# A change to a kernel

A Trainium2 kernel in raw Bass. Each change is traced through the code before it is run; then its result is given, and at the end why.

## The inputs

From the reference program:

~~~python
D_MODEL = 1024
BATCH = 1
SEQ = 512
DEPTH = 1
FOX_HEADS = 4
FOX_HEAD_DIM = D_MODEL // 16
RET_HEADS = 4
RET_HEAD_DIM = D_MODEL // 16
GDN_HEADS = 4
GDN_HEAD_DIM = D_MODEL // 8
FOX_WIDTH = FOX_HEADS * FOX_HEAD_DIM
RET_WIDTH = RET_HEADS * RET_HEAD_DIM
GDN_WIDTH = GDN_HEADS * GDN_HEAD_DIM
D_MIX = FOX_WIDTH + RET_WIDTH + GDN_WIDTH
Q_BLOCK = 128
RET_CHUNK = 128
GDN_CHUNK = 64
CONV_WIDTH = 4
RET_ANGLE_BASE = 10000.0
N_GROUPS = 4
EXPERTS_PER_GROUP = 8
TOP_K_EXPERTS = 2
EXPERT_FF = D_MODEL // 4
NORM_EPS = 1e-6
IN_SPLITS = (FOX_WIDTH, FOX_WIDTH, FOX_WIDTH, FOX_HEADS,
             RET_WIDTH, RET_WIDTH, RET_WIDTH, RET_WIDTH,
             GDN_WIDTH, GDN_WIDTH, GDN_WIDTH, GDN_WIDTH, GDN_HEADS, GDN_HEADS)
D_IN = sum(IN_SPLITS)
kernel_name = "hybrid_fox_retnet_gdn_hmoe"
F32 = jnp.float32
~~~

The reference program's inputs, by name, type and shape:

~~~text
x: float32 [1, 512, 1024]
norm1_w: float32 [1, 1024]
w_in: float32 [1, 1024, 3852]
fox_forget_bias: float32 [1, 4]
gdn_conv_w: float32 [1, 4, 1536]
gdn_a_log: float32 [1, 4]
gdn_dt_bias: float32 [1, 4]
gdn_norm_w: float32 [1, 128]
w_out: float32 [1, 1024, 1024]
norm2_w: float32 [1, 1024]
router_group_w: float32 [1, 1024, 4]
router_group_b: float32 [1, 4]
router_expert_w: float32 [1, 1024, 32]
router_expert_b: float32 [1, 4, 8]
expert_w1: float32 [1, 4, 8, 1024, 256]
expert_w3: float32 [1, 4, 8, 1024, 256]
expert_w2: float32 [1, 4, 8, 256, 1024]
final_norm_w: float32 [1024]
~~~

## The kernel

This version passes the check below. Parts that the changes do not touch are left out, as marked.

~~~python
from contextlib import ExitStack
import math
import numpy as np
import concourse.bass as bass
from concourse import mybir
F32 = mybir.dt.float32
F32R = mybir.dt.float32r
BF16 = mybir.dt.bfloat16
I32 = mybir.dt.int32
U32 = mybir.dt.uint32
ACT = mybir.ActivationFunctionType
ALU = mybir.AluOpType
AX_X = mybir.AxisListType.X
P = 128
D = 1024
S = 512
T = S // P
KC = D // P
HK = KC // 2
NH = 4
# ... lines 21 to 23 left out
NG = 4
EG = 8
NE = NG * EG
FF = 256
CAP = 64
PAIRS = NE // 2
NEG = -1e30
LEVELS = 6
HB = P // 2
# ... lines 33 to 44 left out
OUTB = [(0, 512), (512, 256), (768, 256)]
# ... lines 46 to 53 left out
for _g, (_n, _i, _parts, _, _, _, _kind) in enumerate(GRANULES):
    _at += _i < _parts - 1
    PART_DONE[_g] = _at if _i < _parts - 1 else ("y", _n, (T if _kind == "n" else 2) - 1)
# ... lines 57 to 86 left out
PW = [S - j * P for j in range(T)]
POFF = [sum(PW[:j]) for j in range(T)]
def tensor_orders():
# ... lines 90 to 140 left out
    b += [("hT", c) for c in range(4)] + [("lg",)] + [("hT", c) for c in range(4, KC)] + [("hTl",), ("rank",)]
# ... lines 142 to 144 left out
for _base, _order in ((0, ORDER_A), (4, ORDER_B)):
    _uses, _at, _held = [0] * 4, 0, None
    for _name in _order:
# ... lines 148 to 150 left out
        BANK[_name] = (_base + _b, _uses[_b])
        _uses[_b] += 1
        if _name == ("lg",):
            _held = _b
# ... lines 155 to 162 stand in the diff
NCONST = _at
RING = 4096
NSTAY = CONST["tri"][0]
def constant_table():
    c = np.zeros((P, NCONST), np.float32)
    def put(name, v):
        a, n = CONST[name]
# ... lines 170 to 172 left out
    put("tri", row <= col)
    put("rankm", row < col)
    put("ident", row == col)
    put("strict", row < col)
    put("ones", np.ones((P, P)))
    bits = np.concatenate([np.where(col > row, NEG, 0.0), row == col], 1).astype(np.float32).view(np.uint32) >> 16
    put("negmask", bits.astype(np.uint16).view(np.float32))
    blk = row // HB * HB + np.arange(HB)[None, :]
    put("nM1", -((row % 2 == 0) & (blk == row + 1)).astype(np.float32))
    put("id64", row == blk)
# ... lines 183 to 187 left out
    dm = []
    for h in range(NH):
        rel = np.arange(S)[None, :] - row
        dm.append(np.where(rel >= 0, np.exp(np.maximum(rel, 0) * math.log1p(-(2.0 ** (-5 - h)))), 0.0) * HD ** -0.5)
    put("dm", np.stack(dm, 1))
# ... lines 193 to 198 left out
    put("iota", np.tile(np.arange(CAP).reshape(4, 16).T.ravel(), (P, 1)))
    put("tok1", pos + 1)
    put("thr", np.tile(np.arange(8) * CAP, (P, 1)))
    put("desc", np.tile(NE - np.arange(NE), (P, 1)))
    put("gdesc", np.tile(NG - np.arange(NG), (P, 1)))
    put("eps", np.full((P, 1), EPS))
    put("eps128", np.full((P, 1), EPS * P))
    return c
def build(nc, consts, x, n1w, w_in, foxb, convw, alog, dtb, gnw, w_out, n2w, rgw, rgb, rew, reb,
          ew1, ew3, ew2, fnw, out):
    KB = 1024
    BASE = RING + 128
    C0 = 1056
# ... lines 212 to 219 left out
    R3 = R4 + 20 * KB
    with ExitStack() as ctx:
        def at(name, shape, offset, dt=F32):
            return nc.alloc_sbuf_tensor_at(name, shape, dt, offset=BASE + offset)
        def sem(name):
            return ctx.enter_context(nc.semaphore(name))
        arena = ctx.enter_context(nc.sbuf_tensor("arena", [P, (229344 - BASE) // 4 - 16], F32))
        CT = at("CT", [P, NCONST], C0)
        def const(name, *dims):
            a, n = CONST[name]
            v = CT[:, a:a + n]
            return v if not dims else v.rearrange(dims[0], **dims[1])
        tri, ident, strict = const("tri"), const("ident"), const("strict")
        maskb = const("negmask").bitcast(BF16)
        ones, eps = const("ones"), const("eps")
        nM = const("nM", "p (l n) -> p l n", dict(l=LEVELS - 1))
        id64 = const("id64")
        dm = const("dm", "p (h n) -> p h n", dict(h=NH))
# ... lines 238 to 240 left out
        assert C0 + NCONST * 4 <= R1
# ... lines 242 to 244 left out
        PRB = at("PRB", [P, NG + NE], q0 + 128)
        PCW = at("PCW", [P, 4, 12], q0 + 288)
        PGN = at("PGN", [P, P], q0 + 480)
        assert q0 + 480 + 512 <= C0
        hHi = at("hHi", [P, KC, S], R1, F32R)
        hLo = at("hLo", [P, KC, S], R1 + 16 * KB, F32R)
# ... lines 251 to 255 left out
        assert 3 * gsz <= 16 * KB
        assert 7 * gsz <= 29 * KB
        X0 = at("X0", [P, T, D], RM)
        mix = at("mix", [P, T, D], RM)
# ... lines 260 to 283 left out
        def pair(name, slot):
            return [at(f"{name}{i}", [P, NH, P], R4 + (slot * 2 + i) * 2 * KB) for i in range(2)]
# ... lines 286 to 289 left out
        def compact(a, n):
            return a.rearrange("p h n -> p (h n)")[:, n * NH * HB:(n + 1) * NH * HB].rearrange("p (h n) -> p h n", h=NH)
        Xc, Uc, Yc = [compact(a, 0) for a in Xm], [compact(a, 1) for a in Xm], [compact(a, 0) for a in Ym]
        UP, DN = slice(0, HB), slice(HB, P)
        rqT = at("rqT", [P, 2, S], R4)
        rkT = at("rkT", [P, 2, S], R4 + 4 * KB)
        retP = [at("retP0", [P, sum(PW)], R4 + 8 * KB), at("retP1", [P, sum(PW)], R1 + 8 * KB)]
        oretT = [at(f"oretT{i}", [P, S], R4 + (13 + 2 * i) * KB) for i in range(2)]
        St = at("St", [P, NH, P], R4 + 18 * KB)
        qT = at("qT", [P, NH, S], R3)
        kT = at("kT", [P, NH, S], R3 + 8 * KB)
        vb = at("vb", [P, T, NH, P], R3 + 16 * KB)
        kbg = at("kbg", [P, T, NH, P], R3 + 24 * KB)
        ktail = at("ktail", [P, T, NH, P], R3 + 32 * KB)
        gsq = [at(f"gsq{t}", [P, NH, P], R3 + (8 + 2 * t) * KB) for t in range(T)]
        sm0 = -(-(R2 + 7 * gsz) // 32) * 32
        keep = at("keep", [P, 136], sm0)
        assert sm0 + 544 <= RM
# ... lines 308 to 324 left out
        pb = [ctx.enter_context(nc.psum_tensor(f"bank{i}", [P, 512], F32)) for i in range(8)]
        full = [sem(f"full{i}") for i in range(8)]
        free = [sem(f"free{i}") for i in range(8)]
        s_const = sem("s_const"); s_const2 = sem("s_const2"); s_n1 = sem("s_n1"); s_cw = sem("s_cw"); s_par = sem("s_par")
        s_x = [sem(f"s_x{t}") for t in range(T)]
        raw_full = [sem(f"raw_full{i}") for i in range(3)]
        whi_done = sem("whi_done"); wlo_done = sem("wlo_done"); half_used = sem("half_used")
        ssx_done = sem("ssx_done"); xn_done = sem("xn_done"); hhi_done = sem("hhi_done")
        act_self = sem("act_self"); dve_self = sem("dve_self"); pool_self = sem("pool_self")
        tap0_done = sem("tap0_done"); silu_done = sem("silu_done")
        z_in = sem("z_in"); gexp_in = sem("gexp_in"); gexp_done = sem("gexp_done"); gates_done = sem("gates_done")
        cum_done = sem("cum_done"); rows_done = sem("rows_done"); cexp_done = sem("cexp_done")
        vb_done = sem("vb_done"); s_bw = sem("s_bw"); s_cB = sem("s_cB"); s_gB = [sem(f"s_gB{t}") for t in range(T)]; xe_done = sem("xe_done")
        sq_done = sem("sq_done"); root_done = sem("root_done"); ss_read = sem("ss_read"); kt_done = sem("kt_done")
        d_raw = sem("d_raw"); d_exp = sem("d_exp"); ds_ready = sem("ds_ready")
        di_ready = sem("di_ready"); qg_ready = sem("qg_ready")
        uinit = sem("uinit")
        y_copied = sem("y_copied")
        rot_done = sem("rot_done")
        sx_ready = sem("sx_ready"); pe_ready = sem("pe_ready"); pf_ready = sem("pf_ready"); foxh_done = sem("foxh_done"); gsq_read = sem("gsq_read"); scores_read = sem("scores_read")
        zg_done = sem("zg_done"); sqr_done = sem("sqr_done"); ssr_done = sem("ssr_done"); rtr_done = sem("rtr_done")
        mixr_done = sem("mixr_done"); mixg_done = sem("mixg_done"); rk_done = sem("rk_done"); silu2_done = sem("silu2_done"); s_x2 = sem("s_x2in")
        s_out = sem("s_out")
        def psum(name):
            return pb[BANK[name][0]]
# ... lines 350 to 357 left out
        def vb4(name, r=slice(0, P)):
            return psum(name)[r, 0:NH * HB].rearrange("p (h n) -> p h n", h=NH)
# ... lines 360 to 369 left out
        x2 = at("x2", [P, T, D], R3)
        W1_AT = [125 * KB, 93 * KB, 29 * KB, R3]
        W3_AT = [141 * KB, 109 * KB, 45 * KB, 13 * KB]
        W2_AT = [157 * KB, 77 * KB, 61 * KB]
        x2T = at("x2T", [P, KC, S], R3 + 16 * KB)
        sqj = at("sqj", [P, 256], R3 + 32 * KB)
        rtA = at("rtA", [P, 1024], R3 + 32 * KB)
        rtB = at("rtB", [P, 1024], R3 + 36 * KB)
        fnr = at("fnr", [KC, P], 177 * KB)
        rw = at("rw", [P, KC, NG + NE], R3 + 40 * KB)
        n2p = at("n2p", [P, KC], R3 + 40 * KB + KC * (NG + NE) * 4)
# ... lines 381 to 397 stand in the diff
        tok_i = [at(f"tok{i}", [P, 1], ix0 + 32 * (i + 4), I32) for i in range(3)]
        dsts = at("dsts", [P, PAIRS], ix0 + 224, I32)
        assert ix0 + 224 + 16 * PAIRS <= 229344 - BASE
        TG = at("TG", [P, T, PAIRS, 4], R3 + 38 * KB)
        slot = at("slot", [P, PAIRS, 3], ix0 + 224 + 4 * PAIRS)
        Mb = at("Mb", [P, T * NE], R3 + 39 * KB, BF16)
        rankb = at("rankb", [P, P], R3 + 39 * KB + 256, BF16)
        onesb = at("onesb", [P, P], R3 + 39 * KB + 512, BF16)
        yt = [at(f"yt{i}", [P, 2, D], W1_AT[2] + 8 * KB * i) for i in range(T)]
        jk = at("jk", [P, D], W1_AT[0])
        selT = at("selT", [P, S], W1_AT[0] + 4 * KB)
        zt = at("zt", [P, D], R3 + 32 * KB)
        rv4 = lambda a, n, w: (rtA if n == 0 else rtB)[:, a:a + T * w].rearrange("p (t n) -> p t n", t=T)
        Wt, rank, oh1, oh2, LG = rv4(0, 0, NE), rv4(128, 0, NE), rv4(256, 0, NE), rv4(384, 0, NE), rv4(512, 0, NG + NE)
# ... lines 412 to 416 left out
        npi = at("npi", [P, 1], R3 + 32 * KB + 4 * 736, I32)
        ml, t32, ge = rv4(0, 1, NE), rv4(128, 1, NE), rv4(384, 1, NG)
        us = rv4(956, 0, PAIRS)
        goh, gd, t8 = rv4(760, 0, NG), rv4(940, 0, NG), rtA[:, 724:732]
        m1, m2, e1, mg = rv4(776, 0, NG), rv4(792, 0, NG), rv4(808, 0, NG), rv4(824, 0, NG)
        cbd = nc.dram_tensor("cbd", [2, NH * T, P], F32, kind="Internal")
        h2d = nc.dram_tensor("h2d", [S, D], F32, kind="Internal")
# ... lines 424 to 430 stand in the diff
        rexp_in = sem("rexp_in"); rexp_done = sem("rexp_done")
        m_done = sem("m_done"); route_done = sem("route_done")
# ... lines 433 to 439 stand in the diff
        oyA = sem("oyA"); oyB = sem("oyB"); scattered = [sem(f"scattered{i}") for i in range(2)]; s_fn = sem("s_fn")
        s_y = [sem(f"s_y{t}") for t in range(T)]
        s_zero = sem("s_zero"); zero_set = sem("zero_set"); gw_ready = sem("gw_ready"); tok_ready = sem("tok_ready"); rows_half = sem("rows_half"); first_half = sem("first_half"); w3_half = sem("w3_half"); fn_full = sem("fn_full"); w1_half = sem("w1_half")
        selt_full = sem("selt_full"); last_full = sem("last_full"); yy_done = sem("yy_done")
        FNB = (1, 2)
        LAST = [(0, 3), (4, 7), (5, 6), (0, 3)]
        acc_done = sem("acc_done")
# ... lines 447 to 452 stand in the diff
            n = e.value_load(npi[0:1, 0:1], min_val=1, max_val=S // CAP)
            with e.Fori(0, n) as p:
                for u in range(PAIRS):
                    unit(p, u)
# ... lines 457 to 464 left out
        def _(sp):
# ... lines 466 to 468 left out
            sp.dma_start(CT[:, 0:NSTAY], consts[:, 0:NSTAY]).then_inc(s_const, 16)
            sp.dma_start(n1b[:, :], n1w[0:1, :].broadcast_to([P, D])).then_inc(s_n1, 16)
# ... lines 471 to 484 left out
            sp.dma_start(CT[:, NSTAY:], consts[:, NSTAY:]).then_inc(s_const2, 16)
            for dst, src in ((PDT[:, :], dtb[0:1, :].broadcast_to([P, 4])),
                             (PAL[:, :], alog[0:1, :].broadcast_to([P, 4])),
                             (PFB[:, :], foxb[0:1, :].broadcast_to([P, 4])),
                             (PRB[:, 0:NG], rgb[0:1, :].broadcast_to([P, NG])),
                             (PRB[:, NG:], reb.rearrange("a g e -> a (g e)").broadcast_to([P, NE])),
# ... lines 491 to 517 left out
                if 4 <= g < 12:
                    sp.dma_start(yd.ap().rearrange("(a p) d -> a p d", p=P)[g - 4], zt[:, :]).then_inc(s_zero, 16)
            def residual(t):
                sp.dma_start(x2[:, t, :], x[0, t * P:(t + 1) * P, :]).then_inc(s_x2, 16)
            def load_w1(u):
# ... lines 523 to 536 stand in the diff
            wait_full(sp, ("fO", NFOX - 1))
            load_w1(0)
            load_w3(0)
            granule(GR_IN + 4)
            sp.wait_ge(mixg_done, NH)
            sp.dma_start(n2p[:, :], n2w[0].rearrange("(c p) -> p c", p=P),
                         allow_slow_non_contiguous=True).then_inc(s_rw, 16)
            sp.dma_start(rw[:, :, 0:NG], rgw[0].rearrange("(c p) g -> p c g", p=P)).then_inc(s_rw, 16)
            sp.dma_start(rw[:, :, NG:], rew[0].rearrange("(c p) g -> p c g", p=P)).then_inc(s_rw, 16)
            granule(GR_IN + 5)
            granule(GR_IN + 6)
            granule(GR_IN + 7)
            wait_read(sp, ("mT", MT[-1]))
            load_w1(1)
            load_w3(1)
# ... lines 552 to 558 stand in the diff
                    wait_read(sp, ("y", NIN + n, t))
                cs = slice(OUTB[n][0], sum(OUTB[n]))
                sp.dma_start(h2d.ap().rearrange("(t p) d -> p t d", p=P)[:, :, cs], x2[:, :, cs]).then_inc(s_h2d, 16)
# ... lines 562 to 568 stand in the diff
            wait_read(sp, ("hT", KC - 2))
            wait_read(sp, ("hT", KC - 1))
            sp.wait_ge(rows_half, 1)
            sp.dma_start(w1[3][:, 0, :], w1v[3][:, 0, :]).then_inc(w1_half, 16)
            sp.wait_ge(xt_full, 2)
            sp.dma_start(w1[3][:, 1, :], w1v[3][:, 1, :]).then_inc(w1_full[3], 16)
            sp.dma_start(fnr[:, :], fnw.rearrange("(c p) -> c p", p=P)).then_inc(s_fn, 16)
            sp.wait_ge(route_done, 1)
            n = sp.value_load(npi[0:1, 0:1], min_val=1, max_val=S // CAP)
            with sp.Fori(0, n) as p:
                for u in range(PAIRS - 3):
                    U = p * PAIRS + u
                    if u < 4:
                        sp.wait_ge(gate_full, U + 2)
                        load_w1(u + 4)
# ... lines 584 to 590 stand in the diff
                            load_w3(u + 4)
                        else:
                            h = slice(0, HK * FF)
                            sp.dma_start(w3[3][:, :, h], w3v[PAIRS - 1][:, :, h]).then_inc(w3_half, 16)
                            h = slice(HK * FF, KC * FF)
                            sp.dma_start(w3[3][:, :, h], w3v[PAIRS - 1][:, :, h]).then_inc(w3_full[3], 16)
                with sp.If(p + 1 < n):
                    sp.wait_ge(slots_freed, p * PAIRS + PAIRS + 3)
# ... lines 599 to 606 stand in the diff
            for t in range(T):
                sp.dma_start(yt[t][:, :, :], yd.ap().rearrange("(k t p) d -> t p k d", k=2, p=P)[t]).then_inc(s_y[t], 16)
            for t in range(T):
                for i in range(2):
                    sp.wait_ge(fin_done, 2 * t + i + 1)
                    cs = slice(i * 512, (i + 1) * 512)
                    sp.dma_start(outv[t][:, cs], yt[t][:, 1, cs]).then_inc(s_out, 16)
            sp.wait_ge(s_out, 32 * T)
        @block.tensor
        def _(pe):
            order = {0: list(ORDER_A), 1: list(ORDER_B)}
            def begin(name):
                b, n = BANK[name]
                assert order[b // 4].pop(0) == name, name
                if n:
                    pe.wait_ge(free[b], n)
                return pb[b]
# ... lines 624 to 663 left out
            def blocks(name, f, parts=(UP, DN)):
                ps = begin(name)
                for h in range(NH):
                    for r in parts:
                        m = f(h, r, ps[r, h * HB:(h + 1) * HB])
# ... lines 669 to 671 left out
            def task(k):
                if k[0] == "vt":
                    h = k[1]
                    pe.wait_ge(silu_done, h + 1)
                    four(k, lambda t, o: pe.transpose(o, vS[h % 2][:, t * P:(t + 1) * P], ident))
                elif k[0] == "gcum":
                    pe.wait_ge(gates_done, 1)
                    ps = begin(k)
                    mm(ps[:, 0:16], tri, gg)
                    mm(ps[:, 16:32], ones, gg)
                    pe.matmul(ps[:, 32:48], tri, lf, start=True, stop=False)
                    pe.matmul(ps[:, 32:48], ones, lfc, start=False, stop=True)
                    mm(ps[0:16, 64:192], gg, tri)
                    pe.matmul(ps[0:16, 192:320], lf, tri, start=True, stop=False)
                    end(pe.matmul(ps[0:16, 192:320], lfc, ones, start=False, stop=True), k)
                elif k[0] == "ss":
                    ps = begin(k)
                    for h in range(NH):
                        pe.wait_ge(sq_done, NH * k[1] + h + 1)
                        m = mm(ps[32 * h:32 * h + 32, :], ones[:, 0:32], nrm[NH * k[1] + h][:, :])
                    end(m, k)
                elif k[0] == "ssT":
                    wait_read(pe, ("ss", k[1]))
                    four(k, lambda t, o: pe.transpose(o, sst[:, t * P:(t + 1) * P], ident))
                elif k[0] == "kt":
                    h = k[1]
                    four(k, lambda t, o: pe.transpose(o, kT[:, h, t * P:(t + 1) * P], ident))
                elif k[0] == "prep":
# ... lines 700 to 702 left out
                    four(("bB", t), lambda h, o: mm(o, br[:, 4 * t + h:4 * t + h + 1].broadcast_to([P, P]), ident))
# ... lines 704 to 901 left out
            for t in range(T):
# ... lines 903 to 905 left out
                if t < T - 1:
                    pe.matmul(ps[:, (t + 1) * NE:T * NE], onesb[:, :],
                              Mb[:, t * NE:(t + 1) * NE].unsqueeze(1).broadcast_to([P, T - 1 - t, NE]),
                              start=False, stop=False, skip_group_check=True)
            for t in range(T):
                m = pe.matmul(ps[:, T * NE:(T + 1) * NE], onesb[:, :], Mb[:, t * NE:(t + 1) * NE], start=False,
# ... lines 912 to 914 left out
            def first_rows(tiles):
                for t in tiles:
                    for c in range(KC):
                        m = pe.matmul(pb[1 + c // 4][:, (c % 4) * P:(c % 4 + 1) * P], x2[:, t, c * P:(c + 1) * P],
                                      sel[:, t, :, :], start=(t == 0 and c % 4 == 0), stop=(t == T - 1), skip_group_check=True)
                return m
            def columns(rows, q, at, a, b):
                for t in range(T):
                    m = pe.matmul(pb[0][:, at + a:at + b], rows[:, t, :, :], TG[:, t, q:q + 1, a:b], start=(t == 0), stop=(t == T - 1),
# ... lines 924 to 929 left out
            def turn(U, s, use):
                pe.wait_ge(gathered[s], use * 16 + 16)
                pe.wait_ge(xt_ready, 2 * U + 2)
                for c in range(KC):
                    m = pe.transpose(pb[1 + c // 4][:, (c % 4) * P:(c % 4 + 1) * P], xg[s][:, c * P:(c + 1) * P], ident)
                m.then_inc(xt_full, 1)
            def start(p):
                if isinstance(p, int):
# ... lines 938 to 942 left out
                    columns(sel1, 1, 4, 0, 1).then_inc(idx_full, 1)
# ... lines 944 to 947 left out
                    columns(sel1, 1, 4, 1, 4).then_inc(idx_full, 1)
# ... lines 949 to 952 left out
            def norm_rows(chunks):
                for c in chunks:
                    m = pe.matmul(pb[FNB[c // HK]][:, (c % HK) * P:(c % HK + 1) * P],
                                  ident[0:KC, c:c + 1].broadcast_to([KC, P]), fnr[:, :], start=True, stop=True,
                                  skip_group_check=True)
                return m
            def unit(p, u):
# ... lines 960 to 967 left out
                for c in range(KC):
                    for e in range(2):
                        r = slice(e * CAP, (e + 1) * CAP)
                        m = pe.matmul(pb[3][r, 0:FF], xT[:, c, r], w1[u % 4][:, e, c * FF:(c + 1) * FF],
                                      start=(c == 0), stop=(c == KC - 1), skip_group_check=True)
# ... lines 973 to 975 left out
                if u == PAIRS - 1:
                    pe.wait_ge(idx_ready, U + 2)
                    for t in range(T):
                        m = pe.transpose(pb[0][:, t * P:(t + 1) * P], sel[:, t, :, :].rearrange("p a n -> p (a n)"), ident)
                    m.then_inc(selt_full, 1)
                    pe.wait_ge(s_fn, 16)
# ... lines 982 to 987 left out
                for c in range(KC):
                    if u == PAIRS - 1 and c == HK:
                        pe.wait_ge(w3_full[3], (p * 4 + 3) * 16 + 16)
                    for e in range(2):
                        r = slice(e * CAP, (e + 1) * CAP)
                        m = pe.matmul(pb[7][r, 0:FF], xT[:, c, r], w3[u % 4][:, e, c * FF:(c + 1) * FF],
                                      start=(c == 0), stop=(c == KC - 1), skip_group_check=True)
# ... lines 995 to 997 left out
                if u + 1 < PAIRS:
                    turn(U + 1, (u + 1) % 3, third(p, u + 1))
                pe.wait_ge(hid_ready, U + 2)
                pe.wait_ge(ht_ready, U + 1)
                for c in range(2):
                    m = pe.transpose(pb[4][:, c * P:(c + 1) * P], hid[:, c, :], ident)
                m.then_inc(ht_full, 1)
                if u == PAIRS - 1:
                    norm_rows(range(6, KC)).then_inc(fn_full, 1)
# ... lines 1007 to 1013 stand in the diff
                    for c in range(2):
# ... lines 1015 to 1021 stand in the diff
            for t in range(T):
                for i, b in enumerate(LAST[t]):
                    if t == 0:
# ... lines 1025 to 1031 stand in the diff
            if g >= 2:
                used = PART_DONE[g - 2]
                if isinstance(used, int):
                    e.wait_ge(half_used, used)
                else:
# ... lines 1037 to 1039 left out
        def _(act):
# ... lines 1041 to 1048 left out
            def squares(t):
# ... lines 1050 to 1053 left out
                act.activation(ssx[:, t:t + 1], ssx[:, t:t + 1], ACT.Sqrt, scale=1.0 / D, bias=eps).then_inc(ssx_done, 1)
# ... lines 1055 to 1062 left out
            release(act.activation(PCW[:, :, :].rearrange("p k b -> p (k b)"), pb[BANK[("par",)][0]][:, 0:48], ACT.Copy), ("par",))
# ... lines 1064 to 1072 left out
            def evac(n):
                kind, what, _, w = GROUPS[n]
                if kind == "n":
                    for t in range(T):
# ... lines 1077 to 1083 left out
                        elif what == "zb":
                            cp(mix[:, t, GW + 260:D], ps[:, 0:252])
# ... lines 1086 to 1128 left out
            def task(k):
# ... lines 1130 to 1141 left out
                elif k[0] == "ssT" and k[1] == 1:
                    act.wait_ge(ss_read, 2)
                    act.activation(rks, ssk, ACT.Sqrt, bias=eps)
                    act.activation(rqs[:, :], ssq, ACT.Sqrt, scale=float(P), bias=const("eps128")).then_inc(root_done, 1)
# ... lines 1146 to 1156 left out
                elif k[0] == "silu":
                    act.wait_ge(z_in, 3)
                    act.activation(mix[:, :, 256:D], mix[:, :, 256:D], ACT.Silu).then_inc(silu2_done, 1)
# ... lines 1160 to 1234 left out
            act.activation(ssn, ssn, ACT.Sqrt, scale=1.0 / P, bias=eps).then_inc(rtr_done, 1)
            act.activation(ssx4, ssx4, ACT.Sqrt, scale=1.0 / HD, bias=eps).then_inc(rtr_done, 1)
# ... lines 1237 to 1267 left out
            act.activation(ss2, ss2, ACT.Sqrt, scale=1.0 / D, bias=eps).then_inc(ss2_done, 1)
# ... lines 1269 to 1273 left out
            def turned(U):
                act.wait_ge(xt_full, U + 2)
                act.wait_ge(up_full, U + 1)
                for c in range(HK):
                    m = act.activation(xT[:, c, :], pb[1][:, c * P:(c + 1) * P], ACT.Copy, scale=n2p[:, c:c + 1])
                m.then_inc(xt_ready, 1)
            def unit(p, u):
# ... lines 1281 to 1284 left out
                act.activation(sa[:, :], pb[3][:, 0:FF], ACT.Silu, scale=slot[:, u, 0:1]).then_inc(sa_ready, 1)
                if u == PAIRS - 1:
                    act.wait_ge(selt_full, p + 1)
                    act.activation(selT[:, :], pb[0][:, :], ACT.Copy)
                act.wait_ge(ht_full, U + 2)
                act.activation(hidT[:, :, :], pb[4][:, 0:2 * P].rearrange("p (c n) -> p c n", n=P), ACT.Copy).then_inc(ht_ready, 1)
# ... lines 1291 to 1293 left out
            act.activation(PDT[0:1, 0:1], eps[0:1, :], ACT.Sqrt)
            for t in range(T):
# ... lines 1296 to 1298 left out
                act.activation(ssf[:, t:t + 1], ssf[:, t:t + 1], ACT.Sqrt, scale=1.0 / D, bias=eps).then_inc(ssf_done, 1)
        @block.gpsimd
        def _(pool):
# ... lines 1302 to 1332 left out
            def masked(t):
                i = t % 2
                pool.wait_ge(d_exp, t + 1)
                pool.tensor_tensor(Ym[i][:, :, :], Dm[i][:, :, :], bc(strict), ALU.mult).then_inc(ds_ready, 1)
                pool.tensor_tensor(Dm[i][:, :, :], Dm[i][:, :, :], bc(tri), ALU.mult).then_inc(di_ready, 1)
# ... lines 1338 to 1359 left out
            for t in range(T):
                m4 = mix[:, t, GW:D].rearrange("p (h n) -> p h n", h=NH)
# ... lines 1362 to 1368 left out
            pool.tensor_tensor(osq[:, :, :], oret[:, :, :], oret[:, :, :], ALU.mult).then_inc(sqr_done, 1)
            for g in range(GR_IN, GR - 2):
                weight_low(g + 2)
                if g == GR_IN + 2:
                    pool.wait_ge(s_rw, 48)
# ... lines 1374 to 1380 stand in the diff
                pool.sem_inc(pool_step, 1)
                pool.indirect_dma_start(xg[s][:, :], None, h2d.ap()[:, :],
                                        bass.IndirectOffsetOnAxis(ap=tok_i[s][:, 0:1].bitcast(U32), axis=0),
                                        bounds_check=S - 1, oob_is_err=False).then_inc(gathered[s], 16)
            def scatter(U, o):
                pool.wait_ge(oyA, U + 2)
                pool.wait_ge(oyB, U + 2)
# ... lines 1388 to 1394 stand in the diff
                    scatter(U, u % 2)
                if u + 3 < PAIRS:
                    gather(U + 3, s)
            def start(p):
# ... lines 1399 to 1411 left out
        def _(dve):
# ... lines 1413 to 1423 left out
            for one_ahead in (idx_full, idx_ready, xt_full, xt_ready, xt_ready, gate_full, sa_ready, up_full, hid_ready, ht_full, ht_ready, oyA, oyB):
# ... lines 1425 to 1431 left out
            def token_low(t):
                for i in range(2):
# ... lines 1434 to 1436 left out
                    cs = slice(4 * i, 4 * i + 4)
                    j = dve.tensor_tensor(hLo[:, cs, tk], psum(name)[:, :].rearrange("p (c n) -> p c n", n=P),
                                          hHi[:, cs, tk].bitcast(F32), ALU.subtract)
# ... lines 1440 to 1448 left out
            def evac(n):
# ... lines 1450 to 1452 left out
                for b in range(2):
# ... lines 1454 to 1458 left out
                    for s in (1, 2, 3):
                        j = dve.scalar_tensor_tensor(out=a[:, s:S], in0=psum(name)[:, 0:S - s],
                                                     scalar=PCW[:, 3 - s, blk:blk + 1], in1=a[:, s:S],
# ... lines 1462 to 1496 left out
            def task(k):
# ... lines 1498 to 1557 left out
                elif k[0] == "prep":
# ... lines 1559 to 1581 left out
                    dve.tensor_tensor(Yc[i][UP, :, :], Nm[i][UP, :, UP], half(const("nM1"), UP), ALU.mult)
                    link(dve.tensor_tensor(Yc[i][DN, :, :], Nm[i][DN, :, DN], half(const("nM1"), DN), ALU.mult))
                    dve.tensor_tensor(Uc[i], Yc[i], id64.unsqueeze(1).broadcast_to([P, NH, HB]), ALU.add).then_inc(uinit, 1)
# ... lines 1585 to 1717 left out
            dve.tensor_copy(rankb[:, :], const("rankm"))
# ... lines 1719 to 1752 left out
            gdesc = const("gdesc").unsqueeze(1).broadcast_to([P, T, NG])
            desc = const("desc", "p (g e) -> p g e", dict(g=NG)).unsqueeze(1).broadcast_to([P, T, NG, EG])
# ... lines 1755 to 1759 left out
            beside(dve.tensor_tensor(ge, ge, gdesc, ALU.mult))
            link(dve.tensor_tensor(eq, eq, desc, ALU.mult))
# ... lines 1762 to 1769 left out
            link(dve.tensor_tensor(eq, eq, desc, ALU.mult))
# ... lines 1771 to 1778 left out
            link(dve.tensor_scalar(t32, Mt, -8.0 * S, 8.0 * S, ALU.mult, ALU.add))
            name = ("rank",)
            wait_full(dve, name)
            link(dve.tensor_tensor(rank, psum(name)[:, 0:T * NE].rearrange("p (t n) -> p t n", t=T), t32, ALU.add))
# ... lines 1783 to 1786 left out
            def token_columns():
                dve.tensor_copy(TG[:, :, :, 1], r2.unsqueeze(2).broadcast_to([P, T, PAIRS]))
                b1 = const("tok1").unsqueeze(2).broadcast_to([P, T, NE])
                link(dve.scalar_tensor_tensor(out=Wt, in0=oh2, scalar=float(S), in1=b1, op0=ALU.mult, op1=ALU.add))
# ... lines 1791 to 1793 left out
            def passes_needed():
                link(dve.tensor_reduce(cmax, psum(("rank",))[:, T * NE:(T + 1) * NE], AX_X, ALU.max))
                link(dve.tensor_scalar(t8, const("thr"), cmax, None, ALU.is_lt))
# ... lines 1797 to 1816 left out
            def one_hots(U, q, rows=sel):
# ... lines 1818 to 1821 left out
                it = const("iota").unsqueeze(1).broadcast_to([P, 2 * T, CAP]).rearrange("p (t e) n -> p t e n", t=T)
                dve.tensor_tensor(rows[:, :, :, :], it, ev.broadcast_to([P, T, 2, CAP]), ALU.is_equal).then_inc(sel_ready, 1)
            def token_numbers(q, s, at, step, turned):
                link2(dve.tensor_scalar(emp[:, :], pb[0][:, at:at + 1], 0.0, 4.0 * 2 * S, ALU.is_equal, ALU.mult), step + 1)
                link2(dve.scalar_tensor_tensor(out=col(dsts, q), in0=pb[0][:, at:at + 1], scalar=-1.0, in1=emp[:, :],
                                               op0=ALU.add, op1=ALU.add), step + 2)
                dve.wait_ge(xt_full, turned + 1)
                dve.tensor_scalar(tok_i[s][:, :], col(dsts, q), (S - 1) | (4 * S), None, ALU.bitwise_and).then_inc(idx_ready, 1)
            def entries(U, q, s, turned):
                dve.wait_ge(idx_full, U + 2)
                dve.tensor_copy(slot[:, q, 0:3], pb[0][:, 1:4])
                token_numbers(q, s, 0, U * 2, turned)
            def turned(U):
                dve.wait_ge(xt_full, U + 2)
                dve.wait_ge(up_full, U + 1)
                dve.tensor_tensor(xT[:, 4:8, :], pb[2][:, :].rearrange("p (c n) -> p c n", n=P),
# ... lines 1838 to 1841 left out
            def unit(p, u):
# ... lines 1843 to 1847 left out
                dve.scalar_tensor_tensor(out=hid[:, :, :].rearrange("q c p -> q p c"), in0=v(pb[7][:, 0:FF]),
                                         scalar=slot[:, u, 1:2], in1=v(sa[:, :]), op0=ALU.mult,
# ... lines 1850 to 1852 left out
                if u == 0:
                    dve.wait_ge(gathered[0], third(p, 0) * 16 + 16)
                if u + 3 < PAIRS:
                    entries(U + 3, u + 3, s, U + 1)
                if u + 4 < PAIRS:
# ... lines 1858 to 1868 stand in the diff
                    one_hots(0, 0)
                    one_hots(1, 1, sel1)
                    difference()
                    token_columns()
# ... lines 1873 to 1879 left out
                    dve.tensor_copy(slot[:, 0:2, 0:3], pb[0][:, 0:8].rearrange("p (k n) -> p k n", k=2)[:, :, 1:4])
                    token_numbers(0, 0, 0, 2, 0)
                else:
                    dve.tensor_scalar(rank, rank, -float(CAP), None, ALU.add).then_inc(next_rank, 1)
# ... lines 1884 to 1893 left out
            def finish(t):
# ... lines 1895 to 1897 left out
                for i, b in enumerate(FNB):
                    cs = slice(i * 512, (i + 1) * 512)
                    dve.scalar_tensor_tensor(out=yt[t][:, 1, cs], in0=yt[t][:, 0, cs], scalar=rf[:, t:t + 1], in1=pb[b][:, :],
                                             op0=ALU.mult, op1=ALU.mult).then_inc(fin_done, 1)
            for t in range(T):
                dve.wait_ge(yy_done, t + 1)
                dve.wait_ge(last_full, t + 1)
                for i, b in enumerate(LAST[t]):
                    cs = slice(i * 512, (i + 1) * 512)
                    j = dve.tensor_tensor(yt[t][:, 0, cs], pb[b][:, :], yt[t][:, 0, cs], ALU.add)
# ... lines 1908 to 1914 left out
_OUTS = [((1, S, D), "float32")]
def kernel(**inputs):
# ... lines 1917 to 1924 left out
    for name in _INS:
        a = _np.asarray(inputs[name])
        if name in ("expert_w1", "expert_w3"):
            a = a.reshape(NE, KC, P, FF).transpose(0, 2, 1, 3).reshape(NE, P, KC * FF)
# ... lines 1929 to 1937 left out
~~~

## The check

Each version is built for the chip and then run in the instruction-level simulator with its race detector on. The run must end, and the outputs must be finite and agree with the reference within bounds. A version can fail by a data race, a semaphore race, a deadlock, NaN or inf, wrong values, a read of memory that it has not written, or a refusal by the build. The simulator fills memory that was never written with NaN and refuses most reads of bytes that still belong to an earlier tile. The race detector takes semaphore waits and drains, with what follows from them, as order. Queue order serves between TensorE's matmuls and transposes, except in the row-tile case below; on another engine it does not order a compute instruction's write after an earlier compute instruction's read, whatever the distance. It also counts as data races, when nothing orders them, two engines on one PSUM bank and 32-partition quadrant, reads included; two matmuls from different row tiles of one tiling mode into one bank and quadrant; and two Pool instructions in which different Q7 cores both read or both write the same 16 partitions, the cores being counted from each operand's start partition. A wait on an engine's compute instruction covers its earlier compute instructions. Most reads of SBUF or PSUM bytes last written under another tensor's name are refused, padding included.

## Change 1, to the kernel above

~~~diff
--- before.py
+++ after.py
@@ -155,8 +155,8 @@
         _at += 1
 CONST = {}
 _at = 0
-for _name, _n in [("ident", P), ("eps", 1), ("eps128", 1), ("ones", P), ("iota", CAP), ("tok1", T), ("thr", 8),
-                  ("desc", NE), ("gdesc", NG), ("rankm", P), ("tri", P), ("strict", P), ("negmask", P), ("nM1", HB), ("id64", HB),
+for _name, _n in [("ident", P), ("eps", 1), ("iota", CAP), ("tok1", T), ("desc", NE), ("gdesc", NG),
+                  ("thr", 8), ("eps128", 1), ("ones", P), ("rankm", P), ("tri", P), ("strict", P), ("negmask", P), ("nM1", HB), ("id64", HB),
                   ("cos", T * 32), ("sin", T * 32), ("nM", (LEVELS - 1) * HB), ("dm", NH * S)]:
     CONST[_name] = (_at, _n)
     _at += _n
@@ -381,17 +381,20 @@
         assert R3 + 40 * KB + KC * (NG + NE + 1) * 4 <= 229344 - BASE
         w1 = [at(f"w1_{i}", [P, 2, KC * FF], W1_AT[i]) for i in range(4)]
         w3 = [at(f"w3_{i}", [P, 2, KC * FF], W3_AT[i]) for i in range(4)]
-        w2 = [at(f"w2_{i}", [P, 2, 2 * D], W2_AT[i]) for i in range(3)]
+        hid0 = C0 + -(-CONST["thr"][0] * 4 // 32) * 32
+        W2_AT = [a + e * 8 * KB for a in W2_AT for e in range(2)] + [hid0 + 3 * KB]
+        NW2 = len(W2_AT)
+        w2 = [at(f"w2_{i}", [P, 2 * D], W2_AT[i]) for i in range(NW2)]
         xT = at("xT", [P, KC, P], 173 * KB)
         xg = [at(f"xg{i}", [P, D], R3 + (16 + 4 * i) * KB) for i in range(3)]
-        oy0 = C0 + -(-NSTAY * 4 // 32) * 32
-        oy = [at(f"oy{i}", [P, D], oy0 + 4 * i * KB) for i in range(2)]
-        assert oy0 + 8 * KB <= W3_AT[3] <= C0 + CONST["dm"][0] * 4 + 8 * KB and C0 + CONST["dm"][0] * 4 <= W3_AT[3]
-        sa = at("sa", [P, FF], R3 + 28 * KB)
-        hid = at("hid", [P, 2, P], R3 + 29 * KB)
-        hidT = at("hidT", [P, 2, P], R3 + 30 * KB)
+        oy = at("oy", [P, D], R3 + 28 * KB)
+        pad = at("pad", [P, 2, KC], 177 * KB + 512)
+        assert W2_AT[-1] + 8 * KB <= W3_AT[3] <= C0 + CONST["dm"][0] * 4 + 8 * KB and C0 + CONST["dm"][0] * 4 <= W3_AT[3]
+        sa = at("sa", [P, FF], hid0)
+        hid = at("hid", [P, 2, P], hid0 + KB)
+        hidT = at("hidT", [P, 2, P], hid0 + 2 * KB)
         sel = at("sel", [P, T, 2, CAP], R3 + 36 * KB)
-        sel1 = at("sel1", [P, T, 2, CAP], R3 + 29 * KB)
+        sel1 = at("sel1", [P, T, 2, CAP], hid0 + KB)
         ix0 = R3 + 41 * KB + 192
         emp = at("emp", [P, 1], ix0)
         dst_i = [at(f"dst{i}", [P, 1], ix0 + 32 * (i + 1), I32) for i in range(2)]
@@ -424,7 +427,7 @@
         yd = nc.dram_tensor("yd", [2 * S, D], F32, kind="Internal")
         w1v = ew1.rearrange("(a q) p n -> q p a n", a=2)
         w3v = ew3.rearrange("(a q) p n -> q p a n", a=2)
-        w2v = ew2[0].rearrange("(a g) e (p c) d -> (g e) p a (c d)", a=2, c=2)
+        w2v = ew2[0].rearrange("(a g) e (p c) d -> (g e) a p (c d)", a=2, c=2)
         outv = out[0].rearrange("(t p) d -> t p d", p=P)
         s_rw = sem("s_rw"); ss2_done = sem("ss2_done"); s_h2d = sem("s_h2d")
         rf_done = sem("rf_done"); one_set = sem("one_set"); pass_done = sem("pass_done"); rw_ready = sem("rw_ready"); lg_used = sem("lg_used"); ssp_done = sem("ssp_done"); ssp_sum = sem("ssp_sum"); r2_done = sem("r2_done")
@@ -433,7 +436,7 @@
         slots_freed = sem("slots_freed")
         w1_full = [sem(f"w1_full{i}") for i in range(4)]
         w3_full = [sem(f"w3_full{i}") for i in range(4)]
-        w2_full = [sem(f"w2_full{i}") for i in range(3)]
+        w2_full = [sem(f"w2_full{i}") for i in range(NW2)]
         sel_ready = sem("sel_ready"); idx_full = sem("idx_full"); idx_ready = sem("idx_ready"); gathered = [sem(f"gathered{i}") for i in range(3)]
         xt_full = sem("xt_full"); xt_ready = sem("xt_ready"); up_full = sem("up_full"); gate_full = sem("gate_full"); sa_ready = sem("sa_ready"); loop_self = sem("loop_self"); next_rank = sem("next_rank"); pool_step = sem("pool_step")
         hid_ready = sem("hid_ready"); ht_full = sem("ht_full"); ht_ready = sem("ht_ready")
@@ -447,6 +450,8 @@
         ssf_done = sem("ssf_done"); fin_done = sem("fin_done")
         def third(p, u):
             return p * (6 if u % 3 == 0 else 5) + u // 3
+        def w2_loads(p, h):
+            return p * len(range(h % NW2, 2 * PAIRS, NW2)) + h // NW2 + 1
         def passes(e, unit, start):
             start(0)
             e.wait_ge(route_done, 1)
@@ -523,14 +528,16 @@
                 sp.dma_start(w1[u % 4][:, :, :], w1v[u]).then_inc(w1_full[u % 4], 16)
             def load_w3(u):
                 sp.dma_start(w3[u % 4][:, :, :], w3v[u]).then_inc(w3_full[u % 4], 16)
-            def load_w2(u):
-                sp.dma_start(w2[u % 3][:, :, :], w2v[u]).then_inc(w2_full[u % 3], 16)
+            def load_w2(h):
+                sp.dma_start(w2[h % NW2][:, :], w2v[h // 2][h % 2]).then_inc(w2_full[h % NW2], 16)
             sp.wait_ge(scores_read, 1)
             load_w3(3)
+            load_w2(6)
             wait_full(sp, ("rB", 1))
             residual(0)
             residual(1)
             load_w2(0)
+            load_w2(1)
             sp.wait_ge(gsq_read, 1)
             residual(2)
             residual(3)
@@ -552,7 +559,8 @@
             for n in range(NOUT):
                 if n == NOUT - 1:
                     sp.wait_ge(half_used, PART_DONE[GR - 2])
-                    load_w2(1)
+                    load_w2(2)
+                    load_w2(3)
                     sp.dma_start(w1[2][:, 0, :], w1v[2][:, 0, :]).then_inc(first_half, 16)
                     sp.dma_start(w3[2][:, 0, :], w3v[2][:, 0, :]).then_inc(first_half, 16)
                 for t in range(T):
@@ -562,7 +570,8 @@
             sp.wait_ge(slots_freed, 3)
             sp.dma_start(w1[2][:, 1, :], w1v[2][:, 1, :]).then_inc(w1_full[2], 16)
             sp.dma_start(w3[2][:, 1, :], w3v[2][:, 1, :]).then_inc(w3_full[2], 16)
-            load_w2(2)
+            load_w2(4)
+            load_w2(5)
             sp.wait_ge(s_h2d, 16 * NOUT)
             sp.wait_ge(ssp_done, 1)
             wait_read(sp, ("hTl",))
@@ -584,7 +593,9 @@
                         sp.wait_ge(up_full, U + 2)
                         load_w3(u + 4)
                     sp.wait_ge(slots_freed, U + 4)
-                    load_w2(u + 3)
+                    for h in (2 * u + NW2, 2 * u + NW2 + 1):
+                        if h < 2 * PAIRS:
+                            load_w2(h)
                     if 4 <= u < PAIRS - 4:
                         load_w1(u + 4)
                         if u + 4 < PAIRS - 1:
@@ -599,8 +610,8 @@
                     for u in range(4):
                         load_w1(u)
                         load_w3(u)
-                    for u in range(3):
-                        load_w2(u)
+                    for h in range(NW2):
+                        load_w2(h)
             sp.wait_ge(slots_freed, n * PAIRS + 1)
             sp.wait_ge(scattered[0], n * 128 + 16)
             sp.wait_ge(scattered[1], n * 128)
@@ -1007,7 +1018,8 @@
                 if u + 3 < PAIRS:
                     indices(U + 3, u + 3)
                 pe.wait_ge(ht_ready, U + 2)
-                pe.wait_ge(w2_full[s], third(p, u) * 16 + 16)
+                for e in range(2):
+                    pe.wait_ge(w2_full[(2 * u + e) % NW2], w2_loads(p, 2 * u + e) * 16)
                 pe.wait_ge(oyA, U + 1)
                 pe.wait_ge(oyB, U + 1)
                 for n in range(2):
@@ -1015,7 +1027,7 @@
                         for e in range(2):
                             r = slice(e * CAP, (e + 1) * CAP)
                             m = pe.matmul(pb[5 + n][r, :], hidT[:, c, r],
-                                          w2[s][:, e, c * D + n * 512:c * D + (n + 1) * 512],
+                                          w2[(2 * u + e) % NW2][:, c * D + n * 512:c * D + (n + 1) * 512],
                                           start=(c == 0), stop=(c == 1), skip_group_check=True)
                 m.then_inc(slots_freed, 1)
             n = passes(pe, unit, start)
@@ -1025,7 +1037,7 @@
                         pe.wait_ge((oyA, oyB)[i], n * PAIRS + 1)
                     if t == T - 1 and i == 0:
                         pe.wait_ge(acc_done, 1)
-                    m = pe.matmul(pb[b][:, :], selT[:, t * P:(t + 1) * P], oy[1][:, i * 512:(i + 1) * 512], start=True, stop=True)
+                    m = pe.matmul(pb[b][:, :], selT[:, t * P:(t + 1) * P], oy[:, i * 512:(i + 1) * 512], start=True, stop=True)
                 m.then_inc(last_full, 1)
         def weight_high(e, g):
             e.wait_ge(raw_full[g % 3], 16 * (g // 3 + 1))
@@ -1374,7 +1386,7 @@
                     pool.tensor_tensor(rw[:, :, :], rw[:, :, :], n2p[:, :].unsqueeze(2).broadcast_to([P, KC, NG + NE]),
                                        ALU.mult).then_inc(rw_ready, 1)
             for k in range(2):
-                pool.dma_start(oy[k][:, 0:KC], fnw.rearrange("(p c) -> p c", c=KC)).then_inc(scattered[k], 16)
+                pool.dma_start(pad[:, k], fnw.rearrange("(p c) -> p c", c=KC)).then_inc(scattered[k], 16)
             pool.wait_ge(s_h2d, 16 * NOUT)
             def gather(U, s, ready=2):
                 pool.wait_ge(idx_ready, U + ready)
@@ -1388,7 +1400,7 @@
                 pool.sem_inc(pool_step, 1)
                 pool.indirect_dma_start(yd.ap()[:, :],
                                         bass.IndirectOffsetOnAxis(ap=dst_i[o][:, 0:1].bitcast(U32), axis=0),
-                                        oy[o][:, :], None, bounds_check=2 * S - 1, oob_is_err=False).then_inc(scattered[o], 16)
+                                        oy[:, :], None, bounds_check=2 * S - 1, oob_is_err=False).then_inc(scattered[o], 16)
             def unit(p, u):
                 U, s = p * PAIRS + u, u % 3
                 if u < PAIRS - 1:
@@ -1858,11 +1870,11 @@
                     one_hots(U + 4, u + 4)
                 dve.wait_ge(slots_freed, U + 4)
                 o = u % 2
-                dve.wait_ge(scattered[o], (p * 8 + u // 2) * 16 + 16)
+                dve.wait_ge(scattered[(u - 1) % 2], (p * 8 + (u + 1) // 2) * 16 + 16)
                 dve.tensor_copy(dst_i[o][:, :], dsts[:, u:u + 1])
                 for i, done in enumerate((oyA, oyB)):
                     cs = slice(i * 512, (i + 1) * 512)
-                    dve.scalar_tensor_tensor(out=oy[o][:, cs], in0=xg[s][:, cs], scalar=slot[:, u, 2:3], in1=pb[5 + i][:, :],
+                    dve.scalar_tensor_tensor(out=oy[:, cs], in0=xg[s][:, cs], scalar=slot[:, u, 2:3], in1=pb[5 + i][:, :],
                                              op0=ALU.mult, op1=ALU.add).then_inc(done, 1)
             def start(p):
                 if isinstance(p, int):
~~~

### Trace

1. Hunks in order.
 - CONST order: "thr", "eps128", "ones" and "rankm" move; "iota", "tok1", "desc" and "gdesc" move forward. NSTAY = CONST["tri"][0] still covers the same set.
 - w2: 3 buffers of [P, 2, 2D] become 7 of [P, 2D]. W2_AT is rebuilt, and the seventh sits at hid0 + 3 KB.
 - oy: two buffers become one at R3 + 28 KB. pad is new at 177 KB + 512. sa, hid, hidT and sel1 move to hid0.
 - w2v gets the expert as an outer index; w2_full becomes 7 semaphores; w2_loads is new.
 - SP: early load_w2(6), then 0, 1, then 2, 3, then 4, 5; the loop loads 2u+7 and 2u+8; the reload covers 7.
 - PE: two w2 waits, new w2 indices, final read of oy.
 - Pool: the fnw filler DMAs go to pad; scatter reads oy.
 - DVE: wait on scattered[(u-1)%2], write to oy.

2. CONST offsets in words: ident 0, eps 128, iota 129, tok1 193, desc 197, gdesc 229, thr 233, eps128 241, ones 242, rankm 370, tri 498, strict 626, negmask 754, nM1 882, id64 946, cos 1010, sin 1138, nM 1266, then dm at 1266 + 5*64 = 1586. The old tri offset was the same sum, 128+1+1+128+64+4+8+32+4+128 = 498. NSTAY is therefore unchanged.

3. hid0 = C0 + ceil(932/32)*32 = 1056 + 960 = 2016. sa is 2016..3040, hid 3040..4064, hidT 4064..5088, w2_6 5088..13280. sel1 spans 3040..5088 (T*2*64*4 = 2048 bytes). W3_AT[3] = 13312, so 13280 <= 13312 holds. C0 + 1586*4 = 7400 <= 13312 <= 7400 + 8192 = 15592 also holds, so both printed asserts pass. thr begins at 1056 + 932 = 1988 and runs to 2020; eps128 is 2020..2024; ones 2024..2536; rankm 2536..3048; tri 3048..3560; strict 3560..4072; negmask 4072..4584; nM1 4584..4840; id64 to 5096; cos to 5608; sin to 6120; nM to 7400; dm to 15592.

4. Which constants die under the new tenants? sa (2016..3040) covers the last word of thr, plus eps128, ones and most of rankm. hid and sel1 (3040..5088) cover the rest of rankm, tri, strict, negmask, nM1 and part of id64. w2_6 covers the last two words of id64 and cos, sin, nM and dm.

5. Is thr read after sa is written? `dve.tensor_scalar(t8, const("thr"), cmax, ...)` lies in passes_needed, whose result goes into npi before route_done. sa is first written by ACT in unit(0, 0), after `start(0)` and `e.wait_ge(route_done, 1)` in passes. The read is under CT, and route_done follows it by data flow, so the sa write comes later on ACT. sel1 does not reach thr, since it starts at 3040. Is thr's eighth word at 2016..2020? 1988 + 28 = 2016, so yes, and the ordering closes it for the first pass. passes_needed runs once, because route_done is waited at the value 1 and n is loaded once.

6. eps128 is read by the ACT task ("ssT", 1), early. rankm is read by `dve.tensor_copy(rankb[:, :], const("rankm"))` on DVE. sel1 is written by DVE at `one_hots(1, 1, sel1)`, covering 2536..3048's last 8 bytes. Is this a WAR on DVE within one queue, which the detector does not take as ordered? Between them DVE waits for `wait_full(dve, ("rank",))`, whose PE matmuls read Mb and onesb; the PE rank step also needs rankb, so PE's wait must follow the rankb copy. That completion returns to DVE through the full wait. This closes it, provided the left-out PE wait covers rankb, which its operand requires.

7. ones, tri and strict are read by PE tasks and Pool's masked in the GDN phase. Pool's reads of tri and strict feed ds_ready and di_ready, consumed by PE or DVE long before. DVE's id64 and nM1 reads in prep increment uinit, consumed by PE. ones for PE is read under "ss" and "gcum"; the fox or retention parts may read it too, all before the routing. sa's overlap with ones comes later still.

8. iota, desc, gdesc, tok1, eps and ident now all end before 1988: iota from 1572 to 1828, tok1 to 1844, desc to 1972, gdesc to 1988. eps (1568) is read by ACT at the end and iota in every one_hots. ident is at 1056. All survive below 2016.

9. The early load_w2(6) runs after `sp.wait_ge(scores_read, 1)` and load_w3(3). It overwrites 5088..13280. load_w3(3) already overwrites 13312..29696 of dm there. Old oy0 was 1056 + ceil(1992/32)*32 = 1056 + 2016 = 3072, with oy spanning 3072..11264, filled only late (the Pool filler DMA and the loop). So w2_6 newly hits id64's last two words, cos, sin, nM and the first part of dm at scores_read time. What does scores_read cover? Its name points to the retention scores, the readers of dm; the increment is among the left-out lines. dm heads: each head is 512 words, and head 3 starts at 7400 + 6144 = 13544, so W3_AT[3] = 13312 touches heads 2 and 3 only. Heads 0 and 1 precede them if heads run in order.

10. Are cos and sin dead then? Rotation (rot_done) comes before rqT and rkT, which the scores multiply, so scores_read follows rotation. That closes cos and sin by data flow.

11. Are nM and id64 dead by then? These belong to the GDN inverse: `dve.tensor_tensor(Uc[i], Yc[i], id64...)`, in prep tasks for t = 0..3, and the nM level masks. The order of the retention scores and GDN prep lies in ORDER_A and ORDER_B, whose lists are left out. Is scores_read after the last prep? The next SP wait is `wait_full(sp, ("rB", 1))`, then residual(0) writes x2 at R3, where qT lies. qT is consumed by the GDN chain: x2[:, 0:2] is R3..R3+8 KB, exactly qT. So ("rB", 1) is after qT's last read, then gsq_read, which frees kT's room. W3_AT[3] is taken at scores_read, before those. W2_AT[0] = 157 KB is only taken after ("rB", 1).

12. How could retention order stand against GDN? R4 holds both: `pair` slots sit at R4 + slot*4 KB, and rqT (R4..R4+4 KB), rkT (R4+4..8 KB) and retP0 (R4+8 KB..) occupy the same bytes as Xm, Ym and the like. Retention therefore writes R4 only after the GDN pairs there are finished, since they alias. retP1 is at R1 + 8 KB. So the writes into rqT follow the last GDN inverse, whose nM and id64 reads build those pair tiles. Because rqT must follow the final inverse that used Xm at slot 0 or its neighbours, scores_read comes after the nM and id64 reads. St at R4 + 18 KB lies outside retention's tiles, so the GDN state scan may still run; it does not read nM.

13. strict and tri (the Pool masks) are not touched by w2_6, and negmask (4072..4584) ends below 5088.

14. w2 buffers 0..5 are the old three split at 157, 165, 77, 85, 61 and 69 KB. Buffer h%7 serves unit h//2. Old prefetch loaded u = 0 after ("rB", 1), u = 1 after half_used, u = 2 after slots_freed 3. New: h 0,1; 2,3; 4,5 at the same points, the same bytes. The w2v row rearrange "(g e) a p (c d)" indexed [h//2][h%2] gives [p, 2D], which matches [P, 2D].

15. Loop loads: PAIRS = 16, 32 halves. SP's loop is `range(PAIRS - 3)`, u = 0..12, loading 2u+7 and 2u+8 after slots_freed U + 4. The prologue leaves 3, since SP waits `slots_freed, 3`, so U + 4 means unit U is done. At u = 0: halves 7 and 8 replace slots 0 and 1, which held halves 0 and 1 of unit 0. At u = 5: 17 and 18 replace 10 and 11. At u = 12: 31 loads, 32 is skipped. All of 7..31 are loaded. For 2u+7, the old half is 2u; for 2u+8 it is 2u+1; both belong to unit u.

16. w2_loads: slot i has len(range(i, 32, 7)) loads per pass: i = 0..3 five, i = 4..6 four. For h = 31, 31%7 = 3, index 4, value 5 in pass 0. In pass 1, h = 0 gives 5 + 1 = 6. `p` may be a loop register; `p * len(...) + const` is affine as third is. One semaphore with two loads in flight? Slot reload follows PE's use, which waited the earlier count. This closes.

17. The reload waits `slots_freed, p*PAIRS + PAIRS + 3`, so all units of the pass are done, then loads 0..6. Unit 15 is done, so slots 2 and 3 (halves 30, 31) and slot 6 (half 27) are free.

18. oy is single at R3 + 28..32 KB. xg spans R3 + 16..28 KB. Old sa, hid, hidT and sel1 occupied 28..31 KB there. x2T is R3 + 16..32 KB and must be read before oy's first write: DVE's first write comes after slots_freed 4, behind PE work after the logits, so it is dead. x2T's readers are PE logits (and hTl), and DVE waited on later PE results.

19. WAR on oy: unit u's DVE write must follow unit u-1's scatter. `scattered[(u - 1) % 2] >= (p*8 + (u+1)//2)*16 + 16`. Scatter increments, after one filler each: scattered[0] reaches 16 + 16*(p*8 + j+1) after unit 2j. For u = 1: scattered[0] >= 32, which is unit 0 done. For u = 2: scattered[1] >= 32, unit 1 done. For u = 15: scattered[0] >= 9*16 = 144, unit 14 done. For u = 0: scattered[1] >= p*128 + 16, filler or the previous pass's unit 15.

20. dst_i[o] overwrite at u needs unit u-2's scatter. That was waited by DVE at u - 1. At p = 1, u = 0, unit 14's scatter was waited at u = 15. Pool's scatter of unit 15: `if u < PAIRS - 1` and the final selT matmul on oy suggest the last unit is scattered only when another pass follows.

21. SP's final waits are scattered[0] >= n*128 + 16 and scattered[1] >= n*128.  The printed counts agree: one filler plus 8n - 1 scatters on semaphore 1 is n*128. The between-pass scatter of unit 15 lies in left-out lines, yet the passing `scattered[1] >= p*128 + 16` at u = 1 already required it. The new wait needs it one unit earlier. Could Pool hold it until DVE's unit 0 finishes? `scatter` itself waits only for `oyA` and `oyB` at U + 2, both already set.

22. Does the single oy make a cycle? DVE u waits for scatter u-1; Pool's scatter u-1 waits for oyA and oyB of u-1, set by DVE earlier. Pool's preceding gather(u+1) needs idx_ready from `entries`, issued in DVE's unit u-2, before its oy wait. No cycle follows. The last PE read is of unit 15's oy after `n*PAIRS + 1` on both semaphores, and oyB covers the second half.

23. pad occupies 181760..181824, directly above fnr (177 KB + 512 bytes), and the two fillers use disjoint 32-byte parts. Its earlier tenant is in R4's tail, probably St: Pool has waited `s_rw, 48`, and SP issued those loads after `mixg_done, NH`, so the GDN state is dead. R3's value is left out; the asserts allow at most 225120 - 42656 = 182464, and pad needs R3 >= 181824. That cannot be summed from the printed lines.

24. sel1, hid and hidT keep the aliasing they had (sel1 = hid plus hidT), so PE's reads of sel1 before the hid write keep their waits. Matmul operands keep their shapes: hidT[:, c, r] with w2 [P, 512], still row r of bank 5 + n.

25. Weighing. No certain fault appears. The riskiest new access is the early `load_w2(6)` over cos, sin, nM and low dm; `sp.wait_ge(scores_read, 1)` closes it, with the R4 aliasing of rqT over the GDN pair tiles. A data race there or at a late unseen read of ones is the main remaining possibility. A pass is forecast.

Verdict before the run: it passes the check (chance of passing: 77 in 100).

### Result

The version passed the check. It also gave the right result on a Trainium2 chip.

## Why change 1 passed

A near version failed with a data race:

~~~text
RaceCondition: Single-core race (core 0)
WRITE(x2T_139) without proper synchronization with prior op WRITE(oy_165) that updates scattered to 16, but this WRITE only waited on scattered >= 0. The prior op is SDMA packets on SWDGE queue 0 (qPoolDynamic) engines 0,1,2,3,4,5,6,7,8,9,10,11,12,13,14,15 (#0 on engine 0).
Prior Instruction I-5994 :  PL DMACopy out=[dt.float32@oy_165_set:[[1024, 128], [1, 8]]] in=[dt.float32@in_final_norm_w_dram_set:[[8, 128], [1, 8]]] queue=qPoolDynamic mode=Copy oob_is_err=True cce_op=AluOpType.bypass single_packet=False ant_dge_precooked=False  update:S[scattered]+=16
[cut]
~~~

From that version to this one (the hunks that bear on the fault; 4 others are left out):

~~~diff
--- before.py
+++ after.py
@@ -389,4 +389,5 @@
         xg = [at(f"xg{i}", [P, D], R3 + (16 + 4 * i) * KB) for i in range(3)]
         oy = at("oy", [P, D], R3 + 28 * KB)
+        pad = at("pad", [P, 2, KC], 177 * KB + 512)
         assert W2_AT[-1] + 8 * KB <= W3_AT[3] <= C0 + CONST["dm"][0] * 4 + 8 * KB and C0 + CONST["dm"][0] * 4 <= W3_AT[3]
         sa = at("sa", [P, FF], hid0)
@@ -1384,5 +1386,6 @@
                     pool.tensor_tensor(rw[:, :, :], rw[:, :, :], n2p[:, :].unsqueeze(2).broadcast_to([P, KC, NG + NE]),
                                        ALU.mult).then_inc(rw_ready, 1)
-            pool.dma_start(oy[:, 0:KC], fnw.rearrange("(p c) -> p c", c=KC)).then_inc(scattered, 16)
+            for k in range(2):
+                pool.dma_start(pad[:, k], fnw.rearrange("(p c) -> p c", c=KC)).then_inc(scattered[k], 16)
             pool.wait_ge(s_h2d, 16 * NOUT)
             def gather(U, s, ready=2):
~~~

The place that could most easily break is the new address of `oy`, `R3 + 28 * KB`. It lies inside `x2T`, which spans R3 + 16 KB to R3 + 32 KB; each chunk takes 2 KB, so `oy[:, 0:KC]` is `x2T[:, 6, 0:8]`. DVE's writes to `oy` come in the loop, behind `dve.wait_ge(slots_freed, U + 4)`, when `x2T` is dead. The filler DMAs do not: Pool issues them after its weight work, before the gathers.

This version sends them to `pad`, by `pool.dma_start(pad[:, k], ...)`, 64 bytes from 181760 to 181824, directly above `fnr` and clear of `x2T`. The near version wrote `oy[:, 0:KC]` instead. Its message names that pair: the filler's write of `oy_165`, and a later write of `x2T_139` that "only waited on scattered >= 0". Nothing made the `x2T` writer wait for the DMA to complete.

The rule behind the message is in the Trainium skill's DMA page: of a DMA's completion counts, only the full one shows that its data has landed. In the kernel before the change the fillers also wrote `oy`, but that `oy` began at `oy0` = 3072, among dead constants and away from `x2T`. A late landing on a chip could overwrite eight `x2T` values per partition; no chip run of the near version is shown.

The trace in hindsight. Step 1 is wrong on one point: `rankm` does not move, its offset being 370 words before and after, and nothing rests on that. Steps 18 and 23 decided it: one placed `oy` under `x2T` and found DVE's first write late enough, the other placed the fillers on `pad` at 181760..181824. Neither says that fillers into `oy` would race with `x2T`, which is what the near version shows, and the final step ranks `load_w2(6)` as the riskiest access instead.

Step 12's order of the GDN pairs rests on left-out slot assignments, step 9's meaning of `scores_read` on a left-out increment, and step 23's `St` and R3 on left-out offsets. The pass settles those doubts for the simulator.

To carry over. When a buffer moves under an earlier tensor's bytes, check every writer of it, including small DMAs that only prime a semaphore before the main loop. The earlier tensor's accesses must be ordered with that DMA's completion, or the DMA must write elsewhere.
